# A change to a kernel

A Trainium2 kernel in Tile. Each change is traced through the code before it is run; then its result is given, and at the end why.

## The inputs

From the reference program:

~~~python
D_MODEL = 1024
BATCH = 1
SEQ = 1024
DEPTH = 1
N_META = 16
BLOCK = 128
PAD = BLOCK - N_META
WINDOW = 128
A_HEADS = 8
A_KV_HEADS = 2
A_HEAD_DIM = 64
B_HEADS = 8
B_HEAD_DIM = 64
B_Q_RANK = 256
B_KV_RANK = 128
IDX_HEADS = 4
IDX_DIM = 64
TOPK_MAX = 256
N_BUCKETS = 32
MAX_DISTANCE = 128
TOTAL_HEADS = A_HEADS + B_HEADS
D_FF = -(-8 * D_MODEL // (3 * 256)) * 256
EPS = 1e-6
NEG = -1e30
IN_WIDTHS = (A_HEADS * A_HEAD_DIM, A_KV_HEADS * A_HEAD_DIM, A_KV_HEADS * A_HEAD_DIM,
             B_Q_RANK, B_KV_RANK, IDX_HEADS * IDX_DIM, IDX_DIM, IDX_HEADS, 2 * D_MODEL)
IN_SPLITS = tuple(sum(IN_WIDTHS[:i + 1]) for i in range(len(IN_WIDTHS) - 1))
D_IN = sum(IN_WIDTHS)
kernel_name = "hybrid_gated_swa_sink_dsa_mla_block"
_drawn_inputs = setup_inputs
def setup_inputs(seed: int = 0) -> dict:
    key = jax.random.key(seed)
    ks = jax.random.split(key, 24)
    f32 = jnp.float32
    def dense(k, shape, fan_in):
        return jax.random.normal(k, shape, f32) * (fan_in ** -0.5)
    def gain(k, shape):
        return 1.0 + 0.05 * jax.random.normal(k, shape, f32)
    return {
        "x": jax.random.normal(ks[0], (BATCH, SEQ, D_MODEL), f32),
        "meta_tokens": jax.random.normal(ks[1], (N_META, D_MODEL), f32),
        "attn_norm_g": gain(ks[2], (DEPTH, D_MODEL)),
        "w_in": dense(ks[3], (DEPTH, D_MODEL, D_IN), D_MODEL),
        "b_gates": 0.02 * jax.random.normal(ks[4], (DEPTH, 2 * D_MODEL), f32),
        "q_norm_g": gain(ks[5], (DEPTH, B_Q_RANK)),
        "kv_norm_g": gain(ks[6], (DEPTH, B_KV_RANK)),
        "w_uq": dense(ks[7], (DEPTH, B_Q_RANK, B_HEADS * B_HEAD_DIM), B_Q_RANK),
        "w_uk": dense(ks[8], (DEPTH, B_KV_RANK, B_HEADS, B_HEAD_DIM), B_KV_RANK),
        "w_uv": dense(ks[9], (DEPTH, B_KV_RANK, B_HEADS, B_HEAD_DIM), B_KV_RANK),
        "idx_k_ln_g": gain(ks[10], (DEPTH, IDX_DIM)),
        "idx_k_ln_b": 0.02 * jax.random.normal(ks[11], (DEPTH, IDX_DIM), f32),
        "sinks": 0.5 * jax.random.normal(ks[12], (DEPTH, A_HEADS), f32),
        "rel_bias": 0.2 * jax.random.normal(ks[13], (N_BUCKETS, TOTAL_HEADS), f32),
        "w_branch_a": dense(ks[14], (DEPTH, A_HEADS * A_HEAD_DIM, D_MODEL), A_HEADS * A_HEAD_DIM),
        "w_branch_b": dense(ks[15], (DEPTH, B_HEADS * B_HEAD_DIM, D_MODEL), B_HEADS * B_HEAD_DIM),
        "w_out": dense(ks[16], (DEPTH, D_MODEL, D_MODEL), D_MODEL),
        "ffn_norm_g": gain(ks[17], (DEPTH, D_MODEL)),
        "w_ffn_gate": dense(ks[18], (DEPTH, D_MODEL, D_FF), D_MODEL),
        "w_ffn_up": dense(ks[19], (DEPTH, D_MODEL, D_FF), D_MODEL),
        "w_ffn_down": dense(ks[20], (DEPTH, D_FF, D_MODEL), D_FF),
        "final_norm_g": gain(ks[21], (D_MODEL,)),
    }
def setup_inputs(seed=0):
    import zlib
    import numpy as np
    out = dict(_drawn_inputs(seed))
    spreads = {}
    factors = {'attn_norm_g': 3.31,
     'b_gates': 8.0,
     'q_norm_g': 8.0,
     'kv_norm_g': 7.14,
     'idx_k_ln_g': 5.895,
     'idx_k_ln_b': 8.0,
     'sinks': 64.0,
     'rel_bias': 2.898,
     'ffn_norm_g': 6.502}
    for name, (base, spread) in spreads.items():
        noise = np.random.default_rng([zlib.crc32(name.encode()), seed]).standard_normal(out[name].shape)
        drawn = base * np.exp(spread * noise) if base else spread * noise
        out[name] = jnp.asarray(drawn.astype(out[name].dtype))
    for name, factor in factors.items():
        out[name] = (out[name] * factor).astype(out[name].dtype)
    return out
~~~

## The kernel

This version passes the check below. Parts that the changes do not touch are left out, as marked.

~~~python
from contextlib import ExitStack, nullcontext
import numpy as np
import concourse.bass as bass
from concourse import mybir
from concourse.masks import make_identity
F32 = mybir.dt.float32
F32R = mybir.dt.float32r
BF = mybir.dt.bfloat16
I32 = mybir.dt.int32
U16 = mybir.dt.uint16
AF = mybir.ActivationFunctionType
ALU = mybir.AluOpType
AX = mybir.AxisListType
PSUM = bass.MemoryType.PSUM
DRAM = bass.MemoryType.DRAM
P = 128
D = 1024
KC = D // P
T = 1024
NB = T // P
NM = 16
C = NM + T
FF = 2816
NF = FF // P
# ... lines 25 to 33 left out
WINOGRAD = {"m1": ("11", "11", None, ((0, 0, ALU.add),)), "m2": ("12", "21", None, ((0, 0, ALU.add),)),
# ... lines 35 to 39 left out
NTH = 5
# ... lines 41 to 53 left out
ONP = (("p", 2), ("dp", 1), ("dp", 1), ("dp", 1), ("p", 2), ("p", 2), ("p", 2), ("p", 2))
WA = dict(tag="wa", unit=512, bufs=4)
ORDER = [(0, 1, 2, 3)] + [(3, 2, 1, 0)] * 2 + [(0, 1, 3, 2)]
# ... lines 57 to 73 left out
def block_kernel(tc, nc, I, out):
    es = ExitStack()
    with es:
        dr = es.enter_context(tc.tile_pool(name="dr", bufs=1, space=DRAM))
        const = es.enter_context(tc.tile_pool(name="const", bufs=1))
        Program(tc, nc, I, out, dr, const).run()
class Program:
    def __init__(self, tc, nc, I, out, dr, const):
        self.tc, self.nc, self.I, self.out, self.dr, self.const = tc, nc, I, out, dr, const
        self.ps_es = ExitStack()
        self.tensor_insts = []
        self.turn = False
    def psum(self, mm, sp, tp, pv, gp=0):
        self.ps_es.close()
        for name, n in (("mm", mm), ("sp", sp), ("tp", tp), ("pv", pv), ("gp", gp)):
            if n:
                pool = self.ps_es.enter_context(self.tc.tile_pool(name=name, bufs=n, space=PSUM, reuse_waits="tile"))
                setattr(self, name, pool)
    def pool(self, name, bufs=1, side=None):
        return self.tc.tile_pool(name=name, bufs=bufs, side=side, reuse_waits="tile")
    def split(self, ps, hi, lo, scale=None, lo_pool=False):
        nc = self.nc
        if scale is None:
            nc.scalar.copy(hi, ps)
        else:
            nc.scalar.activation(hi, ps, AF.Copy, scale=scale)
        if lo_pool:
            nc.gpsimd.tensor_sub(lo, ps, hi.bitcast(F32))
        elif scale is None:
            nc.vector.tensor_sub(lo, ps, hi.bitcast(F32))
        else:
            nc.vector.scalar_tensor_tensor(lo, ps, scale, hi.bitcast(F32), op0=ALU.mult, op1=ALU.subtract)
# ... lines 106 to 129 left out
    def weights(self, pool, src, tag="w", unit=UNIT, raw_bufs=2, bufs=None, lo_dve=False, size=None, raw_pool=None):
# ... lines 131 to 133 left out
        p, kc = srcs[0].shape[:2]
# ... lines 135 to 137 left out
        for k0 in range(0, kc, per):
            kn = min(per, kc - k0)
            t = []
            for nm, dt, bf in zip(tags, (F32R, F32R, F32), (bufs, bufs, raw_bufs)):
                tl = (raw_pool if raw_pool and dt == F32 else pool).tile([p, size or unit], dt, name=nm, tag=nm, bufs=bf)
# ... lines 143 to 151 left out
    def matmul(self, *args, **kw):
        mm = self.nc.tensor.matmul(*args, **kw)
        self.tensor_insts.append(mm.ins)
        return mm
    def transpose(self, *args):
        mm = self.nc.tensor.transpose(*args)
        self.tensor_insts.append(mm.ins)
        return mm
    def mm3(self, ps, terms, after=None, start=True, stop=True, **kw):
        n = len(terms)
        for i, (lh, ll, rh, rl) in enumerate(terms):
            for k, (a, b) in enumerate(((lh, rh), (lh, rl), (ll, rh))):
                first = next(after) if after else None
                with self.tc.issue_after(first) if first else nullcontext():
                    mm = self.matmul(ps, a, b, start=start and i + k == 0, stop=stop and i == n - 1 and k == 2, **kw)
        return mm.ins
# ... lines 168 to 174 left out
        for _ in range(3):
# ... lines 176 to 184 left out
    def setup(self, tmp):
        nc, I, const = self.nc, self.I, self.const
# ... lines 187 to 195 left out
        raw = tmp.tile([rows, P], F32, name="vraw")
# ... lines 197 to 207 left out
        pt = self.tp.tile([P, 512], F32, name="tp", tag="tp")
# ... lines 209 to 219 left out
        pt = self.tp.tile([P, 512], F32, name="tp", tag="tp")
        nc.tensor.transpose(pt[:, :2], self.ln, self.ident[:2, :2])
        nc.vector.tensor_copy(self.lnT, pt[:, :2])
    def bias_tables(self, tmp):
        nc, I = self.nc, self.I
# ... lines 225 to 236 left out
    def load_bias(self, dst, k, h=0):
        src = self.bias_dram[k][:, :, :]
        skew = bass.AP(tensor=src.tensor, offset=src.offset + 127 + NT * h, ap=[[8 * NT - 1, P], [NT, dst.shape[1]], [1, 256]])
        self.nc.sync.dma_start(dst, skew)
    def phase1(self):
        nc, I = self.nc, self.I
# ... lines 243 to 249 left out
        self.ob_dram, self.ya_dram, self.gate_dram = [
            [[self.dr.tile([P, 512], F32, name=f"{nm}_dram{h}{c}") for c in range(n)] for h in range(2)]
# ... lines 252 to 262 left out
        self.xh = [[self.xhp.tile([P, 512], F32R, name=nm, tag=nm, bufs=8) for nm in ("oh", "ol")] for _ in range(KC)]
# ... lines 264 to 302 left out
    def load_x(self, xp):
        nc, I = self.nc, self.I
# ... lines 305 to 313 left out
    def load_index_weights(self):
        nc, src = self.nc, self.win(1152, 324)
# ... lines 316 to 323 left out
    def norm_x(self, xp):
        nc, I = self.nc, self.I
# ... lines 326 to 332 left out
        for half in range(2):
            blocks = list(range(4 * half, 4 * half + 4)) + ([NB] if half == 0 else [])
            ss = st[half]
# ... lines 336 to 358 left out
                pt = self.tp.tile([P, 512], F32, name="tp", tag="tp")
# ... lines 360 to 367 left out
    def x_parts(self, k, c):
        first = NM + 512
# ... lines 370 to 377 left out
    def indexer(self, ip):
        nc, I = self.nc, self.I
# ... lines 380 to 388 left out
            ps = self.mm.tile([P, 512], F32, name="ps", tag="ps")
# ... lines 390 to 399 left out
            pt = self.tp.tile([P, 512], F32, name="tp", tag="tp")
# ... lines 401 to 404 left out
        NBP = NB + 1
# ... lines 406 to 421 left out
            pt = self.tp.tile([P, 512], F32, name="tp", tag="tp")
# ... lines 423 to 430 left out
        ring = ((self.sp, "s"), (self.tp, "tp"), (self.mm, "ps"), (self.sp, "s"), (self.tp, "tp"), (self.mm, "ps"),
                (self.pv, "pv"))
        for j in range(1, NB):
            W = width(j)
            iqt = iqts[j]
            for h in range(4):
                r = wk.tile([P, C], F32, name="relu", tag="relu", bufs=2)
                for at, n in pieces(W):
                    pp, tg = ring[self.alt % len(ring)]
# ... lines 440 to 461 left out
    def proj_tokens(self, lp):
        nc = self.nc
        NBP = NB + 1
# ... lines 465 to 467 left out
        ss = lp.tile([P, 2 * NBP], F32, name="ssq")
        nc.vector.memset(ss, 1.0)
        for part in range(2):
# ... lines 471 to 473 left out
            for b in list(range(NB)) + ([NB] if part else []):
# ... lines 475 to 477 left out
                src = ps[:n, 256 - n0:256]
# ... lines 479 to 486 left out
    def latents(self, lp):
        nc, raw = self.nc, self.lraw
# ... lines 489 to 491 left out
        for bs in ([NB], [0, 1, 2, 3], [4, 5, 6, 7]):
# ... lines 493 to 498 left out
            for c in range(c0, 3):
                pt = self.tp.tile([P, 512], F32, name="tp", tag="tp")
# ... lines 501 to 503 left out
                dst = self.ck if c == 2 else [t[:, c] for t in self.qn]
# ... lines 505 to 509 left out
    def stored(self, lp, ps, dst, scale=None):
# ... lines 511 to 517 left out
    def sparse_inputs(self, lp):
        I, ck, qn = self.I, self.ck, self.qn
# ... lines 520 to 541 left out
    def feature_cols(self, ps, w, wcols, lo, n, after=None):
# ... lines 543 to 562 left out
    def window_setup(self, ap):
        nc = self.nc
        NBP = NB + 1
# ... lines 566 to 571 left out
        raw = ap.tile([P, NBP * P], F32, name="kraw", tag="kraw", bufs=1).rearrange("p (b h d) -> p b h d", b=NBP, h=2)
        for n, bs in ((P, slice(0, NB)), (NM, slice(NB, NBP))):
            nc.sync.dma_start(raw[:n, bs].rearrange("p b h d -> p b (h d)"), self.wv_dram[:n, bs])
            nc.scalar.copy(va[:n, bs, :, 0, :], raw[:n, bs])
# ... lines 576 to 582 left out
    def stacked(self, pool, dst, src):
        nc = self.nc
        raw = pool.tile([P, (NB + 1) * P], F32, name="kraw", tag="kraw", bufs=1)[:, :C]
        self.doubled(raw, src)
        nc.scalar.copy(dst, raw)
        nc.vector.tensor_sub(dst[64:], raw[64:], dst[64:].bitcast(F32))
    def window_queries(self, g, u):
        nc, ap = self.nc, self.ap
        raw = ap.tile([P, 4, 256], F32, name="qraw", tag="qraw", bufs=1)
        for m in range(2):
            src = self.wq_dram[2 * g + m][u // 2][:, 256 * (u % 2):256 * (u % 2) + 256]
            self.doubled(raw[:, 2 * m:2 * m + 2], src.rearrange("(e d) q -> d e q", e=2))
        hi, lo = ap.tile([P, 4, 256], F32R, name="qhi", tag="qhi", bufs=2), self.qlo_a[u % 2]
        nc.scalar.copy(hi, raw)
        nc.gpsimd.tensor_sub(lo[:64], raw[:64], hi[:64].bitcast(F32))
        return hi, lo
    def window_block(self, g, b, accp):
# ... lines 600 to 603 left out
        qc = slice(P * (b % 2), P * (b % 2) + P)
# ... lines 605 to 607 left out
        nm = ap.tile([P, 4], F32, name="nma", tag="nma", bufs=3)
        for hp in range(2):
            ps = self.sp.tile([P, 512], F32, name="s", tag="s")
            for e in range(2):
                h = 2 * hp + e
# ... lines 613 to 615 left out
                nc.vector.tensor_tensor_reduce(out=pr[:, h, :W], in0=s, in1=self.bt_a[:, 4 * g + h, 256 - W:], scale=-1.0,
                                               scalar=self.nsink[:, 4 * g + h:4 * g + h + 1], op0=ALU.add, op1=ALU.min,
                                               accum_out=nm[:, h:h + 1])
        es = ap.tile([P, 4], F32, name="esa", tag="esa", bufs=3)
        su = ap.tile([P, 4], F32, name="sua", tag="sua", bufs=3)
        nc.vector.tensor_add(es, self.sink[:, 4 * g:4 * g + 4], nm)
        nc.scalar.activation(es, es, AF.Exp)
        for h in range(4):
            nc.scalar.activation(pr[:, h, :W], pr[:, h, :W], AF.Exp, bias=nm[:, h:h + 1], scale=-1.0, accum_out=su[:, h:h + 1])
# ... lines 625 to 630 left out
        for i, (blk, at, n) in enumerate(tiles):
            pt = self.tp.tile([P, 512], F32, name="tp", tag="tp")
# ... lines 633 to 638 left out
            self.split(pt[:n], t[0][:n], t[1][:n])
# ... lines 640 to 645 left out
    def merge_heads(self, acc, o):
        nc = self.nc
        a = acc.rearrange("p (c e) q -> p c e q", e=2)
        for e in range(2):
            d = o[64 * e:64 * e + 64]
            nc.scalar.copy(d, a[64:, :, e, :])
            nc.vector.tensor_add(d, a[:64, :, e, :], d)
    def select_topk(self, ap):
# ... lines 654 to 662 left out
        def count(op, at, src, out=cnt):
            for j in rows:
                nc.vector.tensor_scalar(self.mask[j], src[j], at[:, j - 1:j], None, op0=op, op1=ALU.add, accum_out=out[:, j - 1:j])
# ... lines 666 to 674 left out
        for j in rows:
            half = self.mask[j].bitcast(U16)
            src = self.scores[j].bitcast(U16).rearrange("p (n e) -> p n e", e=2)[:, :, 0]
            nc.gpsimd.tensor_scalar(half, src, sign[:, j - 1:j], base[:, j - 1:j], op0=ALU.mult, op1=ALU.add)
# ... lines 679 to 702 left out
    def gates(self, *cuts):
# ... lines 704 to 707 left out
        marks = iter(marks)
        for c in range(16):
            w = self.gate_weights(c) if c else self.gate_w
            for half in range(2 if c < 16 - LATE else 1):
                self.gate(c, half, w, marks, 2 * c + half >= MMG)
    def gate(self, c, half, w, marks, both=False):
        nc = self.nc
        b0 = self.col["b_gates"]
        self.turn = not self.turn
        pool, tag = (self.mm, "ps") if both and self.turn else (self.gp, "gps")
        ps = pool.tile([P, 512], F32, name=tag, tag=tag)
        self.feature_cols(ps, w, slice(0, P), NM + 512 * half, 512, marks)
        t = self.wg.tile([P, 512], F32, name="gt", tag="gt", bufs=2)
        nc.scalar.activation(t, ps, AF.Tanh, scale=0.5, bias=self.vec[:, b0 + c:b0 + c + 1])
        nc.gpsimd.tensor_scalar(t, t, 0.5, 0.5, op0=ALU.mult, op1=ALU.add)
        nc.sync.dma_start(self.gate_dram[half][c], t)
    def phase_b(self):
        nc, I = self.nc, self.I
        self.psum(0, *BP, 1, 1)
        self.marks = []
        with self.pool("kv", side="right") as kvp, self.pool("slb", side="right") as wp:
# ... lines 729 to 731 left out
            first = self.queries(wp, 0, ORDER[0][0], qlo[0])
# ... lines 733 to 740 left out
            for pr in range(4):
                kb, vb = kv
                bt = wp.tile([P, 2, 256], F32, name="bt_b", tag="bt_b", bufs=2)
                self.load_bias(bt, 1, 2 * pr)
                for i, sb in enumerate(ORDER[pr]):
                    q = self.queries(wp, pr, sb, qlo[i % 2]) if pr + i else first
                    self.sparse_block(wp, pr, sb, q, kb, vb, pm, bt)
# ... lines 748 to 752 left out
            self.branch_b(0, self.wg, iter([self.marks[min(len(self.marks) - 1, int(len(self.marks) * a))] for a in at]))
        self.mask_es.close()
    def keys_values(self, kvp, pr):
# ... lines 756 to 760 left out
        raw = kvp.tile([P, NB, 2, 64], F32, name="vraw", tag="vraw", bufs=1)
        wc = slice(P * pr, P * pr + P)
        nc.sync.dma_start(raw.rearrange("p b h d -> p b (h d)"), self.bv_dram[:, :NB, wc])
        nc.scalar.copy(vb[:, :, :, 0, :], raw)
        nc.vector.tensor_sub(vb[:, :, :, 1, :], raw, vb[:, :, :, 0, :].bitcast(F32))
        raw = kvp.tile([64, 64], F32, name="mraw", tag="mraw", bufs=1)
        for e in range(2):
            r = slice(32 * e, 32 * e + NM)
            nc.sync.dma_start(raw[r], self.bv_dram[:NM, NB, P * pr + 64 * e:P * pr + 64 * e + 64])
            v = self.vm[pr % 2][r, e]
            nc.scalar.copy(v[:, :64], raw[r])
            nc.gpsimd.tensor_sub(v[:, 64:], raw[r], v[:, :64].bitcast(F32))
        return kb, vb
    def queries(self, wp, pr, sb, lo):
        nc = self.nc
        raw = wp.tile([P, 2, 256], F32, name="qraw", tag="qraw", bufs=2)
        src = self.bq_dram[pr][sb // 2][:, 256 * (sb % 2):256 * (sb % 2) + 256]
        self.doubled(raw, src.rearrange("(e d) q -> d e q", e=2))
        hi = wp.tile([P, 2, 256], F32R, name="qhi", tag="qhi", bufs=2)
        nc.scalar.copy(hi, raw)
        nc.vector.tensor_sub(lo[:64], raw[:64], hi[:64].bitcast(F32))
        return hi, lo
    def sparse_block(self, wp, pr, sb, q, kb, vb, pm, bt):
# ... lines 784 to 788 left out
        for e in range(2):
            for par in range(2):
                p = prs[par, e] = wp.tile([P, C], F32, name="pb", tag="pb", bufs=NPB)
                self.softmax_row(wp, 2 * sb + par, q, e, P * par, kb, bt, p,
                                 pmq[:, par, 32 * e:32 * e + NM], rs[:, par, e:e + 1])
        self.weighted_values(wp, pr, sb, prs, pmq, rs, vb, pm)
    def softmax_row(self, wp, j, q, h, qc, kb, bt, p, pmq, rs):
# ... lines 796 to 800 left out
        nc.gpsimd.tensor_add(near[:, 256 - nw:], bt[:, h, 256 - nw:], self.mask[j][:, W - nw:])
        init = -LOW
        for at, n in pieces(W):
            ps = self.sp.tile([P, 512], F32, name="s", tag="s")
# ... lines 805 to 807 left out
            for lo, hi, add in ((0, far, self.mask[j][:, at:at + far]), (max(far, 0), n, near[:, 256 - nw:])):
                if hi > lo:
                    nc.vector.tensor_tensor_reduce(out=p[:, at + lo:at + hi], in0=ps[:, lo:hi], in1=add, scale=-1.0, scalar=init,
                                                   op0=ALU.add, op1=ALU.min, accum_out=st[:, 0:1])
                    init = st[:, 0:1]
        nc.scalar.activation(p[:, :W], p[:, :W], AF.Exp, bias=st[:, 0:1], scale=-1.0, accum_out=rs)
        nc.gpsimd.tensor_scalar(pmq, p[:, :NM], 1.0, 1.0, op0=ALU.mult, op1=ALU.mult)
    def weighted_values(self, bp2, pr, sb, prs, pmq, rs, vb, pm):
# ... lines 816 to 821 left out
        nc.gpsimd.tensor_scalar(rb, rs.unsqueeze(3).to_broadcast([P, 2, 2, 64]), 1.0, 1.0, op0=ALU.mult, op1=ALU.mult)
        pt = self.tp.tile([P, 512], F32, name="tp", tag="tp")
# ... lines 824 to 826 left out
        self.split(pt[:64, :256], pmt[0][:64], pmt[1][:64])
        rt = bp2.tile([P, 256], F32, name="rt", tag="rt", bufs=2)
        nc.scalar.copy(rt, pt[:, 256:])
        for e in range(2):
            for r in range(0, 2 * sb + 2, 2):
                last = r == 2 * sb
                pt = self.tp.tile([P, 512], F32, name="tp", tag="tp")
                slots = [(r, 0), (r, 1), (r + 1, 1)] if last else [(r, 0), (r, 1), (r + 1, 0), (r + 1, 1)]
                for i, (rr, par) in enumerate(slots):
                    mm = nc.tensor.transpose(pt[:, P * i:P * i + P], prs[par, e][:, NM + P * rr:NM + P * rr + P], self.ident)
                    self.marks += [mm.ins] if i == len(slots) - 1 else []
                n = P * len(slots)
                t = [bp2.tile([P, 512], F32R, name=nm, tag=nm, bufs=3) for nm in ("pth", "ptl")]
                self.split(pt[:, :n], t[0][:, :n], t[1][:, :n])
                for i in range(2):
                    v = vb[:, r + i, e].rearrange("p o d -> p (o d)")
                    for k in range(2):
                        if last and i:
                            mm = nc.tensor.matmul(acc[:, e, P:], v, t[k][:, 256:384], start=False, stop=False)
                        else:
                            mm = nc.tensor.matmul(acc[:, e, :], v, t[k][:, 256 * i:256 * i + 256], start=r + i + k == 0, stop=False)
                        self.marks.append(mm.ins)
# ... lines 849 to 854 left out
    def load_o(self, pool, src, raw_bufs, bufs=8, lo_pool=True, ring=None):
        out = []
        for c in range(4):
            nm = "wa_raw" if ring else "oraw"
            raw = pool.tile([P, 512], F32, name=nm, tag=nm, bufs=raw_bufs)
            self.nc.sync.dma_start(raw, src[c])
            hi, lo = [(ring or pool).tile([P, 512], F32R, name=nm, tag=nm, bufs=bufs) for nm in ("oh", "ol")]
            self.split(raw, hi, lo, lo_pool=lo_pool)
            out.append((hi, lo))
        return out
    def out_weights(self, pool, nh, lo_dve=False):
        return self.weights(pool, self.I["w_out"][0][:, 512 * nh:512 * nh + 512].rearrange("(k p) n -> p k n", p=P), lo_dve=lo_dve)
    def branch_a(self):
        nc, I = self.nc, self.I
        n = LATE * KC * 3
        marks = iter([self.marks[int(len(self.marks) * LEND * (i - LFREE) / (n - LFREE))] if i >= LFREE else None for i in range(n)])
        for c in range(16 - LATE, 16):
            self.gate(c, 1, self.gate_weights(c), marks)
        pool = self.wg
        o = [self.load_o(pool, [self.oa_dram[half][:, c] for c in range(4)], 2, lo_pool=False, ring=self.xhp) for half in range(2)]
        n = KC * 2 * 4 * 3
        b0 = BSP[0]
        marks = iter([self.marks[int(len(self.marks) * (b0 + (BSP[1] - b0) * i / n))] for i in range(n)])
        for m in range(KC):
            w = self.weights(pool, I["w_branch_a"][0][:, P * m:P * m + P].rearrange("(k p) n -> p k n", p=P), raw_pool=pool, unit=512, bufs=WB)
            for half in range(2):
                hc = slice(512 * half, 512 * half + 512)
                ps = self.gp.tile([P, 512], F32, name="gps", tag="gps")
                self.mm3(ps, [(*w[k], *o[half][k]) for k in range(4)],
# ... lines 884 to 887 left out
                nc.scalar.copy(t, ps)
                nc.gpsimd.tensor_mul(t, t, g)
                nc.sync.dma_start(self.ya_dram[half][m], t)
    def branch_b(self, half, gp, marks=None):
        nc, I, pool = self.nc, self.I, self.wg
        o = self.load_o(pool, self.ob_dram[half], 2, lo_pool=False, ring=gp if half else self.xhp, bufs=4 if half else 8)
        banks = ((self.gp, "gps"), (self.tp, "tp"), (self.sp, "s"), (self.tp, "tp"), (self.sp, "s"))
        for at, m in enumerate(HALF1 if half else range(KC)):
            if half == 0 or m < KC - WB:
                self.wb[m] = self.weights(pool, I["w_branch_b"][0][:, P * m:P * m + P].rearrange("(k p) n -> p k n", p=P), raw_pool=pool, unit=512, bufs=WB)
            w = self.wb[m]
            y, g = [gp.tile([P, 512], F32, name=nm, tag=nm, bufs=GB if half else 2) for nm in ("gt", "ga")]
            nc.sync.dma_start(g, self.gate_dram[half][8 + m])
            self.mixed_in = nc.sync.dma_start(y, self.ya_dram[half][m]).ins
            bank, tag = banks[m % len(banks) if half else 0]
            ps = bank.tile([P, 512], F32, name=tag, tag=tag)
            self.mm3(ps, [(*w[k], *o[k]) for k in range(4)], marks)
            if half:
                nc.vector.tensor_mul(g, g, ps)
                nc.vector.tensor_add(self.X[f"2{m // 4 + 1}"][:, m % 4], y, g)
                self.load_out_weights(at)
            else:
                nm = ("oh", "ol")[m % 2]
                self.mixed.append(self.xhp.tile([P, 512], F32, name=nm, tag=nm, bufs=8))
                nc.vector.tensor_mul(g, g, ps)
                nc.gpsimd.tensor_add(self.mixed[m], y, g)
    def load_out_weights(self, at):
        for name in WOUT_AT.get(at, ()):
            i, j = int(name[0]) - 1, int(name[1]) - 1
            src = self.I["w_out"][0][512 * i:512 * i + 512, 512 * j:512 * j + 512].rearrange("(k p) n -> p k n", p=P)
            with self.tc.issue_after(self.mixed_in):
# ... lines 919 to 928 stand in the diff
            nc.scalar.copy(X[f"1{m // 4 + 1}"][:, m % 4], self.mixed[m])
        with self.pool("merge", side="right") as gp:
# ... lines 931 to 951 stand in the diff
                    self.norm_transposed(self.pending.pop(0))
        self.pending = []
        banks = lambda name: [(self.sp if name in ("m2", "m5") else self.mm).tile(
            [P, 512], F32, name="s" if name in ("m2", "m5") else "ps", tag="s" if name in ("m2", "m5") else "ps") for _ in range(4)]
        self.winograd(X, W, 4, ("m1", "m5", "m6", "m3", "m2", "m7", "m4"), banks, nc.vector, nc.gpsimd, done)
        while self.pending:
            self.norm_transposed(self.pending.pop(0))
        mes.close()
    def winograd(self, a, b, kc, order, banks, seng, teng, done=None):
        nc = self.nc
        a, b, sums = dict(a), dict(b), {}
        def combine(eng, d, name, dst, x, y, op):
            for k in range(kc):
                eng.tensor_tensor(d[dst][:, k], d[x][:, k], d[y][:, k], op=op)
            d[name] = d[dst]
        sub, plus = ALU.subtract, ALU.add
        for at, name in enumerate(order):
            if name == "m5":
                combine(seng, a, "s1", "21", "21", "22", plus)
                combine(teng, b, "t1", "12", "12", "11", sub)
            elif name == "m6":
                combine(seng, a, "s2", "s1", "s1", "11", sub)
                combine(teng, b, "t2", "t1", "22", "t1", sub)
            elif name == "m3":
                combine(seng, a, "s3", "11", "22", "s2", sub)
                combine(teng, b, "t3", "11", "t2", "11", sub)
                combine(seng, a, "s4", "s2", "12", "s2", sub)
                combine(teng, b, "t4", "t2", "t2", "21", sub)
            an, bn, old, to = WINOGRAD[name]
            ps4 = sums[name] = sums[old] if old else banks(name)
            ops = []
            rows = name == "m4" and done
            for k in range(kc):
                ops.append((self.parts(a[an][:, k], self.fwp, ("fhl",), 4, False), self.parts(b[bn][:, k], self.rp, ("th", "tl"), NTH, True)))
            for k, i in [(k, i) for i in range(4) for k in range(kc)] if rows else [(k, i) for k in range(kc) for i in range(4)]:
                c = slice(P * i, P * i + P)
                x, y = ops[k]
                self.mm3(ps4[i], [(x[0][:, c], x[1][:, c], *y)], start=not old and k == 0, stop=k == kc - 1, skip_group_check=bool(old))
                if k < kc - 1:
                    continue
                for half, nh, op in to:
                    h = self.h1[:, 4 * half + i, 512 * nh:512 * nh + 512]
# ... lines 994 to 999 stand in the diff
        self.nc.scalar.activation(junk, self.h1[:, b, 512 * nh:512 * nh + 512], AF.Square, accum_out=ss)
    def row_scale(self, b):
        nc = self.nc
        t = self.hp.tile([P, 3], F32, name="rh", tag="rh", bufs=4)
        v, y, z = [t[:, k:k + 1] for k in range(3)]
        nc.vector.tensor_scalar(v, self.ss[:, b, :1], self.ss[:, b, 1:], D * EPS, op0=ALU.add, op1=ALU.add)
        yi = y.bitcast(I32)
        nc.vector.tensor_scalar(yi, v.bitcast(I32), 1, None, op0=ALU.logical_shift_right)
        nc.vector.tensor_scalar(yi, yi, -1.0, float(0x5F3759DF), op0=ALU.mult, op1=ALU.add)
        for s in (1, 2, 16):
            nc.vector.scalar_tensor_tensor(z, y, y, v, op0=ALU.mult, op1=ALU.mult)
            self.scaled_dve = nc.vector.scalar_tensor_tensor(y, z, -3.0 * s * s, y, op0=ALU.add, op1=ALU.mult).ins
        return y
    def norm_scaled(self, b):
        nc = self.nc
        r = self.row_scale(b)
        x = self.xs[b] = self.hp.tile([P, D], F32, name="xs", tag="xs", bufs=2)
        self.scaled_act = nc.scalar.activation(x, self.h1[:, b, :], AF.Copy, scale=r).ins
    def norm_transposed(self, b):
        nc, x = self.nc, self.xs[b]
        gcol = self.col["ffn_norm_g"]
        for kh in range(2):
            pt = self.sp.tile([P, 512], F32, name="s", tag="s")
            for k in range(4):
                nc.tensor.transpose(pt[:, P * k:P * k + P], x[:, 512 * kh + P * k:512 * kh + P * k + P], self.ident)
            g = self.vec[:, gcol + 4 * kh:gcol + 4 * kh + 4]
            dst = self.B[f"{kh + 1}{b // 4 + 1}"]
            nc.vector.tensor_mul(dst[:, :, P * (b % 4):P * (b % 4) + P], pt.rearrange("p (k t) -> p k t", k=4),
                                 g.unsqueeze(2).to_broadcast([P, 4, P]))
    def phase_ffn(self):
        nc, I = self.nc, self.I
# ... lines 1031 to 1038 stand in the diff
            e.tensor_sub(cut["t1"], cut["12"], cut["11"])
# ... lines 1040 to 1056 stand in the diff
            hi, lo = t[:, 0], t[:, 1]
        else:
# ... lines 1059 to 1113 stand in the diff
            for a, nm in zip(raws, ("w_ffn_gate", "w_ffn_up")):
                r = wp.tile([P, 4, 256], F32, name="fr", tag="fr", bufs=4)
                with self.tc.issue_after(self.mixed_in) if q == 0 else nullcontext():
                    nc.sync.dma_start(r, I[nm][0][512 * kh:512 * kh + 512, 256 * q:256 * q + 256].rearrange("(k p) n -> p k n", p=P))
                for i in range(2):
                    a[f"{i + 1}{kh + 1}"] = r[:, :, P * i:P * i + P]
        def weight(a, name):
            if name == "s2":
                t = wp.tile([P, 2, 4, P], F32, name="fs", tag="fs", bufs=2)
                a["s1"], a["s2"] = t[:, 0], t[:, 1]
                nc.vector.tensor_add(a["s1"], a["21"], a["22"])
                nc.vector.tensor_sub(a["s2"], a["s1"], a["11"])
            elif name == "s3":
                a["s3"] = a["s1"]
                nc.vector.tensor_sub(a["s3"], a["11"], a["21"])
            elif name == "s4":
                a["s4"] = a["s2"]
                nc.vector.tensor_sub(a["s4"], a["12"], a["s2"])
            t = wp.tile([P, 2, 4, P], F32R, name="fhl", tag="fhl", bufs=4)
            hi, lo = t[:, 0], t[:, 1]
# ... lines 1134 to 1182 stand in the diff
def bucket_onehot():
    d = np.maximum(255 - np.arange(NT), 0)
    half = NBUCK // 2
    large = half + (np.log(np.maximum(d, 1).astype(np.float32) / half) / np.float32(np.log(128 / half)) * (NBUCK - half)).astype(np.int32)
    b = np.where(d < half, d, np.minimum(large, NBUCK - 1))
    hot = np.zeros((NBUCK, 2, NT), np.float32)
    hot[b, :, np.arange(NT)] = 1.0
    hot[NBUCK - 1, 1, :] -= 1.0
    return hot
def kernel(**inputs):
    import concourse.bacc as bacc
    import concourse.tile as tile
    from concourse.bass_utils import run_bass_kernel_spmd
    nc = bacc.Bacc("TRN2", target_bir_lowering=False, num_devices=1)
    arrays = {name: np.ascontiguousarray(inputs[name]) for name in _INS}
    arrays["c_hot"] = bucket_onehot()
    I = {k: nc.dram_tensor(f"in_{k}", a.shape, mybir.dt.from_np(a.dtype), kind="ExternalInput").ap() for k, a in arrays.items()}
    out = nc.dram_tensor("out_y", (1, T, D), F32, kind="ExternalOutput").ap()
    with tile.TileContext(nc, schedule_with_timeline_sim=True) as tc:
        block_kernel(tc, nc, I, out)
    r = run_bass_kernel_spmd(nc, [{f"in_{k}": a for k, a in arrays.items()}], core_ids=[0])
    return r.results[0]["out_y"]
~~~

## The check

Each version is built for the chip and then run in the instruction-level simulator with its race detector on. The run must end, and the outputs must be finite and agree with the reference within bounds. A version can fail by a data race, a semaphore race, a deadlock, NaN or inf, wrong values, a read of memory that it has not written, or a refusal by the build. The simulator fills memory that was never written with NaN and refuses most reads of bytes that still belong to an earlier tile. Tile gives a tile its slot at its first write; tiles of one tag take their slots in the order in which the code first writes them, while other ready work may be reordered; a deadlock over slots is found when the kernel is built.

## Change 1, to the kernel above

~~~diff
--- before.py
+++ after.py
@@ -919,10 +919,12 @@
                 self.nc.sync.dma_start(self.W[name], src)
     def phase_mix(self):
         nc, I = self.nc, self.I
-        self.h_es = ExitStack()
+        self.act_dram = {nm: [self.dr.tile([P, 512], F32, name=f"act{nm}_{k}") for k in range(NF // 2)]
+                         for nm in ("11", "12", "22", "s1", "s2", "s3", "s4")}
+        self.h1_dram = [self.dr.tile([P, D], F32, name=f"h1_dram{b}") for b in range(NB)]
+        self.f_es, mes = ExitStack(), ExitStack()
         self.B, self.xs = {}, {}
-        mes = ExitStack()
-        self.fwp = self.h_es.enter_context(self.pool("fwp"))
+        self.fwp = self.f_es.enter_context(self.pool("fwp"))
         xp = mes.enter_context(self.pool("mixed"))
         X, W = self.X, self.W = [{ij: xp.tile([P, 4, 512], F32, name=f"{nm}{ij}") for ij in ("11", "12", "21", "22")} for nm in "xw"]
         for m in range(KC):
@@ -931,21 +933,20 @@
             self.branch_b(1, gp)
         self.xh_es.close()
         self.psum(4, 4, 0, 0)
-        hp = self.hp = self.h_es.enter_context(self.pool("h1", side="right"))
-        self.h1 = hp.tile([P, NB, D], F32, name="h1")
-        self.ss = hp.tile([P, NB, 2], F32, name="ss")
+        bp = self.f_es.enter_context(self.pool("fb", side="right"))
+        for ij in ("11", "21", "12", "22"):
+            self.B[ij] = bp.tile([P, 4, 512], F32, name=f"hb{ij}", tag=f"b{ij}", bufs=1)
+        self.bp = bp
+        hp = mes.enter_context(self.pool("h1", side="right"))
+        self.open_h1(hp)
         for b in range(NB):
             with self.tc.issue_after(self.mixed_in):
                 nc.sync.dma_start(self.h1[:, b, :], I["x"][0][P * b:P * b + P, :])
-        for ij in ("11", "21"):
-            self.B[ij] = hp.tile([P, 4, 512], F32, name=f"hb{ij}")
-        self.rp = self.h_es.enter_context(self.pool("ring", side="right"))
-        self.B["22"] = self.rp.tile([P, 4, 512], F32, name="b22")
-        self.b12_es = ExitStack()
-        self.B["12"] = self.b12_es.enter_context(self.pool("b12", side="right")).tile([P, 4, 512], F32, name="b12")
+        self.rp = mes.enter_context(self.pool("ring", side="right"))
         def done(b, nh):
             self.squares(b, nh)
             if nh == 0:
+                nc.sync.dma_start(self.h1_dram[b], self.h1[:, b, :])
                 self.norm_scaled(b)
                 self.pending.append(b)
                 if len(self.pending) > 1:
@@ -994,6 +995,10 @@
                     nc.vector.tensor_tensor(h, h, ps4[i], op=op)
                     if done and (name, half, nh) in (("m3", 0, 1), ("m2", 0, 0), ("m7", 1, 1), ("m4", 1, 0)):
                         done(4 * half + i, nh)
+    def open_h1(self, hp):
+        self.hp = hp
+        self.h1 = hp.tile([P, NB, D], F32, name="h1")
+        self.ss = hp.tile([P, NB, 2], F32, name="ss")
     def squares(self, b, nh):
         ss = self.ss[:, b, nh:nh + 1]
         junk = self.hp.tile([P, 512], F32, name="sq", tag="sq", bufs=1)
@@ -1031,8 +1036,12 @@
         es = ExitStack()
         tp = es.enter_context(self.pool("tok"))
         B = self.B
-        for nm in ("t1", "t2", "t3", "t4"):
+        for nm in ("t1", "t2", "t4"):
             B[nm] = tp.tile([P, 4, 512], F32, name=f"b{nm}", tag=f"b{nm}", bufs=1)
+        self.Bhi = {nm: tp.tile([P, 4, 512], F32R, name=f"h{nm}", tag=f"h{nm}", bufs=1) for nm in ("11", "21", "t2", "t1", "t3", "22", "t4")}
+        self.Blo = {}
+        self.places = iter(((tp, "spare"), (self.bp, "b11"), (self.bp, "b21"), (tp, "bt2"), (tp, "bt1"), (self.bp, "b12"), (self.bp, "b22")))
+        B["t3"] = B["12"]
         for at, n in CUTS:
             cut = {nm: B[nm][:, :, at:at + n] for nm in B}
             e = nc.gpsimd if at < 128 else nc.vector
@@ -1040,17 +1049,25 @@
             e.tensor_sub(cut["t2"], cut["22"], cut["t1"])
             nc.gpsimd.tensor_sub(cut["t3"], cut["22"], cut["12"])
             nc.gpsimd.tensor_sub(cut["t4"], cut["21"], cut["t2"])
-        self.b12_es.close()
         ap = es.enter_context(self.pool("act"))
-        for q in range(0, NF // 2 - 1, 2):
-            a = {ij: ap.tile([P, 2, 512], F32, name=f"a{ij}", tag=f"a{ij}", bufs=1) for ij in ("11", "12", "21", "22")}
-            self.ffn_hidden(ap, q, B, {ij: t[:, 0] for ij, t in a.items()})
-            self.ffn_hidden(ap, q + 1, B, {ij: t[:, 1] for ij, t in a.items()})
-            self.ffn_down(ap, q, a)
-        self.ffn_last(tp, ap, NF // 2 - 1, B)
+        for q in range(NF // 2):
+            self.ffn_hidden(ap, q)
         es.close()
-        self.h_es.close()
+        self.f_es.close()
+        with self.pool("down") as dp, self.pool("h2", side="right") as hp:
+            self.open_h1(hp)
+            self.ffn_down(dp)
         self.ps_es.close()
+    def operand(self, name):
+        nc, hi = self.nc, self.Bhi[name]
+        if name not in self.Blo:
+            raw = self.B[name]
+            pool, tag = next(self.places)
+            lo = self.Blo[name] = pool.tile([P, 4, 512], F32R, name=f"l{name}", tag=tag, bufs=1)
+            for k in range(4):
+                nc.scalar.copy(hi[:, k], raw[:, k])
+                (nc.gpsimd if k == 3 else nc.vector).tensor_sub(lo[:, k], raw[:, k], hi[:, k].bitcast(F32))
+        return hi, self.Blo[name]
     def parts(self, src, ring, tags, bufs, lo_pool):
         if len(tags) == 1:
             t = ring.tile([P, 2, 512], F32R, name=tags[0], tag=tags[0], bufs=bufs)
@@ -1059,55 +1076,7 @@
             hi, lo = [ring.tile([P, 512], F32R, name=t, tag=t, bufs=bufs) for t in tags]
         self.split(src, hi, lo, lo_pool=lo_pool)
         return hi, lo
-    def ffn_down(self, ap, q, a):
-        nc = self.nc
-        w = [ap.tile([P, 2, D], F32, name=f"wd{i}", tag=f"wd{i}", bufs=1) for i in range(2)]
-        for i in range(2):
-            for k in range(2):
-                r = P * (2 * (q + k) + i)
-                nc.sync.dma_start(w[i][:, k], self.I["w_ffn_down"][0][r:r + P, :])
-        b = {f"{i + 1}{j + 1}": w[i][:, :, 512 * j:512 * j + 512] for i in range(2) for j in range(2)}
-        def banks(name):
-            pool, tag = (self.sp, "s") if name in ("m5", "m2") else (self.mm, "ps")
-            return [pool.tile([P, 512], F32, name=tag, tag=tag) for _ in range(4)]
-        self.winograd(a, b, 2, ("m1", "m5", "m6", "m3", "m7", "m4", "m2"), banks, nc.vector, nc.gpsimd)
-    def ffn_last(self, tp, ap, q, B):
-        nc = self.nc
-        act = [[ap.tile([P, 2, 512], F32R, name=f"act{h}{k}", tag=f"a{h + 1}{k + 1}", bufs=1) for k in range(2)] for h in range(2)]
-        self.ffn_hidden(ap, q, B, None, act)
-        wt = [ap.tile([P, 2, D], F32R, name=f"wl{k}", tag=f"wd{k}", bufs=1) for k in range(2)]
-        wd = []
-        for i in range(2):
-            raw = self.fwp.tile([P, D], F32, name="fr", tag="fr", bufs=4)
-            nc.sync.dma_start(raw, self.I["w_ffn_down"][0][P * (2 * q + i):P * (2 * q + i) + P, :])
-            hi, lo = [t[:, i] for t in wt]
-            nc.scalar.copy(hi, raw)
-            nc.gpsimd.tensor_sub(lo, raw, hi.bitcast(F32))
-            wd.append((hi, lo))
-        fin = [tp.tile([P, 2, D], F32, name=f"fin{k}", tag=f"bt{k + 1}", bufs=1) for k in range(3)]
-        nc.sync.dma_start(fin[0][:, 0, :], self.I["final_norm_g"].unsqueeze(0).to_broadcast([P, D]))
-        nc.gpsimd.tensor_scalar(fin[0][:, 0, :], fin[0][:, 0, :], -1.0 / 256, 1.0, op0=ALU.mult, op1=ALU.mult)
-        for b in (4, 5, 6, 7, 0, 1, 2, 3):
-            half, bc = b // 4, slice(P * (b % 4), P * (b % 4) + P)
-            for nh in range(2):
-                nc_ = slice(512 * nh, 512 * nh + 512)
-                ps = self.sp.tile([P, 512], F32, name="s", tag="s")
-                self.mm3(ps, [(act[half][0][:, i, bc], act[half][1][:, i, bc], wd[i][0][:, nc_], wd[i][1][:, nc_])
-                              for i in range(2)])
-                h = self.h1[:, b, nc_]
-                nc.vector.tensor_add(h, ps, h)
-                self.squares(b, nh)
-            r = self.row_scale(b)
-            y = fin[1 + b // 2 % 2][:, b % 2, :]
-            for nh in range(0, 2, ONP[b][1]):
-                c = slice(512 * nh, 512 * nh + 512 * ONP[b][1])
-                if ONP[b][0][nh] == "p":
-                    nc.scalar.activation(y[:, c], self.h1[:, b, c], AF.Copy, scale=r)
-                    nc.gpsimd.tensor_mul(y[:, c], y[:, c], fin[0][:, 0, c])
-                else:
-                    nc.vector.scalar_tensor_tensor(y[:, c], self.h1[:, b, c], r, fin[0][:, 0, c], op0=ALU.mult, op1=ALU.mult)
-                nc.sync.dma_start(self.out[0, P * b:P * b + P, c], y[:, c])
-    def ffn_hidden(self, ap, q, B, raw, act=None):
+    def ffn_hidden(self, ap, q):
         nc, I, wp = self.nc, self.I, self.fwp
         raws = [{}, {}]
         for kh in range(2):
@@ -1134,49 +1103,135 @@
             nc.scalar.copy(hi, a[name])
             nc.gpsimd.tensor_sub(lo, a[name], hi.bitcast(F32))
             return hi, lo
-        def product(wname, bname):
+        def product(wname, bname, banks=None):
             w = [weight(a, wname) for a in raws]
-            self.turn = not self.turn
-            pool, tag = (self.sp, "s") if self.turn else (self.mm, "ps")
-            banks = [pool.tile([P, 512], F32, name=tag, tag=tag) for _ in range(2)]
+            first = banks is None
+            if first:
+                self.turn = not self.turn
+                pool, tag = (self.sp, "s") if self.turn else (self.mm, "ps")
+                banks = [pool.tile([P, 512], F32, name=tag, tag=tag) for _ in range(2)]
+            hi, lo = self.operand(bname)
             for k in range(4):
-                hi = self.rp.tile([P, 512], F32R, name="th", tag="th", bufs=NTH)
-                lo = self.rp.tile([P, 512], F32R, name="tl", tag="tl", bufs=NTH)
-                late = q == 0 and bname == "21"
-                with self.tc.issue_after(self.scaled_act) if late else nullcontext():
-                    nc.scalar.copy(hi, B[bname][:, k])
-                with self.tc.issue_after(self.scaled_dve) if late and k < 3 else nullcontext():
-                    (nc.gpsimd if k == 3 else nc.vector).tensor_sub(lo, B[bname][:, k], hi.bitcast(F32))
                 for ps, (wh, wl) in zip(banks, w):
-                    self.mm3(ps, [(wh[:, k], wl[:, k], hi, lo)], start=k == 0, stop=k == 3)
+                    self.mm3(ps, [(wh[:, k], wl[:, k], hi[:, k], lo[:, k])], start=first and k == 0, stop=k == 3,
+                             skip_group_check=not first)
             return banks
-        def temp():
-            return [ap.tile([P, 512], F32, name="ft", tag="ft", bufs=8) for _ in range(2)]
-        def added(x, banks, out=None):
-            out = out or temp()
+        def copies(banks):
+            out = [ap.tile([P, 512], F32, name="ft", tag="ft", bufs=8) for _ in range(2)]
             for k in range(2):
-                nc.vector.tensor_add(out[k], banks[k], x[k])
+                nc.scalar.copy(out[k], banks[k])
             return out
-        def swiglu(pair, half, i):
-            gate, up = pair
-            nc.scalar.activation(gate, gate, AF.Silu)
-            dst = raw[f"{half + 1}{i + 1}"] if raw else gate
-            nc.vector.tensor_mul(dst, gate, up)
-            if act:
-                self.split(gate, act[half][0][:, i], act[half][1][:, i])
-        self.turn = True
-        p = product("11", "11")
-        p1 = temp()
-        for k in range(2):
-            nc.scalar.copy(p1[k], p[k])
-        swiglu(added(p1, product("12", "21")), 0, 0)
-        u2 = added(p1, product("s2", "t2"))
-        p5 = product("s1", "t1")
-        u4 = added(u2, p5)
-        u3 = added(u2, product("s3", "t3"), u2)
-        swiglu(added(u3, p5), 1, 1)
-        swiglu(added(u4, product("s4", "22"), u4), 1, 0)
-        swiglu(added(u3, product("22", "t4"), u3), 0, 1)
+        def added(x, banks):
+            for k in range(2):
+                nc.vector.tensor_add(x[k], banks[k], x[k])
+            return x
+        act = {}
+        def swiglu(pair, name, gate=None):
+            g = gate or pair[0]
+            nc.scalar.activation(g, pair[0], AF.Silu)
+            act[name] = ap.tile([P, 512], F32, name=f"a{name}", tag=f"a{name}", bufs=1)
+            nc.vector.tensor_mul(act[name], pair[1], g)
+            if name != "21":
+                nc.sync.dma_start(self.act_dram[name][q], act[name])
+        x = product("11", "11")
+        p1 = copies(x)
+        swiglu(added(p1, product("12", "21")), "11")
+        product("s2", "t2", x)
+        u2 = copies(x)
+        y = product("s1", "t1")
+        p5 = copies(y)
+        product("s3", "t3", x)
+        swiglu(added(p5, x), "22")
+        product("s4", "22", y)
+        swiglu(added(u2, y), "12")
+        product("22", "t4", x)
+        swiglu(x, "21", ap.tile([P, 512], F32, name="ft", tag="ft", bufs=8))
+        s1, s2, s4 = [ap.tile([P, 512], F32, name=nm, tag=nm, bufs=1) for nm in ("s1", "s2", "s4")]
+        nc.vector.tensor_add(s1, act["21"], act["22"])
+        nc.vector.tensor_sub(s2, s1, act["11"])
+        nc.vector.tensor_sub(act["21"], act["11"], act["21"])
+        nc.vector.tensor_sub(s4, act["12"], s2)
+        for nm, t in (("s1", s1), ("s2", s2), ("s3", act["21"]), ("s4", s4)):
+            nc.sync.dma_start(self.act_dram[nm][q], t)
+    def ffn_down(self, dp):
+        nc, I, kc = self.nc, self.I, NF // 2
+        b = {}
+        src = {}
+        def load(ij):
+            i, j = int(ij[0]) - 1, int(ij[1]) - 1
+            b[ij] = [dp.tile([P, 512], F32, name=f"wd{ij}_{k}", tag=f"wd{ij}_{k}", bufs=1) for k in range(kc)]
+            src[ij] = [I["w_ffn_down"][0][P * (2 * k + i):P * (2 * k + i) + P, 512 * j:512 * j + 512] for k in range(kc)]
+        def split(src, hi, lo, pool):
+            nc.scalar.copy(hi, src)
+            (nc.gpsimd if pool else nc.vector).tensor_sub(lo, src, hi.bitcast(F32))
+        fin = [dp.tile([P, 2, D], F32, name=f"fin{k}", tag=f"fin{k}", bufs=1) for k in range(2)]
+        gain = dp.tile([P, D], F32, name="gain")
+        sums = {}
+        for name in ("m1", "m5", "m6", "m3", "m7", "m2", "m4"):
+            an, bn, old, to = WINOGRAD[name]
+            fresh = {"m1": "11", "m5": "12", "m6": "22", "m2": "21"}.get(name)
+            if fresh:
+                load(fresh)
+            last = name == "m4"
+            ops = []
+            pool, tag = (self.sp, "s") if name in ("m5", "m2") else (self.mm, "ps")
+            ps4 = sums[name] = sums[old] if old else [pool.tile([P, 512], F32, name=tag, tag=tag) for _ in range(4)]
+            for k in range(kc):
+                x = dp.tile([P, 512], F32, name="da", tag="da", bufs=6)
+                nc.sync.dma_start(x, self.act_dram[an][k])
+                if fresh:
+                    nc.sync.dma_start(b[fresh][k], src[fresh][k])
+                e = nc.gpsimd if k % 2 else nc.vector
+                if name == "m5":
+                    e.tensor_sub(b["12"][k], b["12"][k], b["11"][k])
+                elif name == "m6":
+                    e.tensor_sub(b["12"][k], b["22"][k], b["12"][k])
+                elif name == "m7":
+                    e.tensor_sub(b["11"][k], b["12"][k], b["11"][k])
+                elif name == "m4":
+                    e.tensor_sub(b["12"][k], b["12"][k], b["21"][k])
+                y = b[{"t1": "12", "t2": "12", "t3": "11", "t4": "12"}.get(bn, bn)][k]
+                if last:
+                    xh, xl, yh, yl = [dp.tile([P, 512], F32R, name=f"{nm}_{k}", tag=tg, bufs=1)
+                                      for nm, tg in (("xh", f"wd11_{k}"), ("xl", f"wd22_{k}"), ("yh", f"wd21_{k}"),
+                                                     ("yl", f"wd12_{k - 1}" if k else "spare"))]
+                else:
+                    xh, xl, yh, yl = [dp.tile([P, 512], F32R, name=nm, tag=nm, bufs=4) for nm in ("xh", "xl", "yh", "yl")]
+                split(x, xh, xl, False)
+                split(y, yh, yl, True)
+                ops.append((xh, xl, yh, yl))
+            if name == "m5":
+                for t in range(NB):
+                    nc.sync.dma_start(self.h1[:, t, :], self.h1_dram[t])
+            if name == "m7":
+                nc.sync.dma_start(gain, I["final_norm_g"].unsqueeze(0).to_broadcast([P, D]))
+                nc.gpsimd.tensor_scalar(gain, gain, -1.0 / 256, 1.0, op0=ALU.mult, op1=ALU.mult)
+            for k, i in [(k, i) for i in range(4) for k in range(kc)] if last else [(k, i) for k in range(kc) for i in range(4)]:
+                c = slice(P * i, P * i + P)
+                xh, xl, yh, yl = ops[k]
+                self.mm3(ps4[i], [(xh[:, c], xl[:, c], yh, yl)], start=not old and k == 0, stop=k == kc - 1, skip_group_check=bool(old))
+                if k < kc - 1:
+                    continue
+                for half, nh, op in to:
+                    t = 4 * half + i
+                    h = self.h1[:, t, 512 * nh:512 * nh + 512]
+                    nc.vector.tensor_tensor(h, h, ps4[i], op=op)
+                    if (name, half, nh) in (("m3", 0, 1), ("m2", 0, 0), ("m7", 1, 1), ("m4", 1, 0)):
+                        self.squares(t, nh)
+                        if nh == 0:
+                            self.final(t, fin[t // 2 % 2][:, t % 2, :], gain)
+    def final(self, b, y, gain):
+        nc = self.nc
+        r = self.row_scale(b)
+        mode, n = ONP[(b + 4) % 8]
+        for nh in range(0, 2, n):
+            c = slice(512 * nh, 512 * nh + 512 * n)
+            if mode[nh] == "p":
+                nc.scalar.activation(y[:, c], self.h1[:, b, c], AF.Copy, scale=r)
+                nc.gpsimd.tensor_mul(y[:, c], y[:, c], gain[:, c])
+            else:
+                nc.vector.scalar_tensor_tensor(y[:, c], self.h1[:, b, c], r, gain[:, c], op0=ALU.mult, op1=ALU.mult)
+            nc.sync.dma_start(self.out[0, P * b:P * b + P, c], y[:, c])
 _INS = ["x", "meta_tokens", "attn_norm_g", "w_in", "b_gates", "q_norm_g", "kv_norm_g", "w_uq", "w_uk", "w_uv",
         "idx_k_ln_g", "idx_k_ln_b", "sinks", "rel_bias", "w_branch_a", "w_branch_b", "w_out", "ffn_norm_g",
         "w_ffn_gate", "w_ffn_up", "w_ffn_down", "final_norm_g"]
~~~

### Trace

1. The diff, hunk by hunk.
- phase_mix: adds DRAM tiles `act_dram` (7 names × 11) and `h1_dram` (8). `f_es` now holds `fwp` and the new right-side pool `fb` (tags b11, b21, b12, b22). `h1` and `ring` move into `mes`. `done` stores h1 rows to DRAM.
- open_h1: sets `self.hp`, `self.h1` and `self.ss`.
- phase_ffn: `Bhi` (7 tiles), `Blo` placed through `places`, and t3 built in place in 12. Hidden passes run q = 0..10, then `ffn_down` runs once in pools `down` and `h2`.
- operand: splits each B operand once.
- ffn_hidden: accumulates several products in the same PSUM banks and stores the activations in DRAM.
- ffn_down and final: a new Winograd pass over 11 k-tiles.

2. mix space. fwp is 40 KiB (fr 16, fs 8, fhl 16), mixed 64, fb 32, h1 with sq and xs 42, ring 20: 198 KiB. The old layout held 40 + 64 + (42 + 16) + (20 + 8) + 8 = 198 KiB, so there is no growth.

3. FFN space. fb 32, tok 24 + 56 + 8 = 88, act 16 + 8 + 6 = 30, fwp 40: 190 KiB plus const. Down: wd 88, da 12, x/y 32, spare 2, fin 16, gain 4, h2 about 34: 188 KiB. The SBUF page of the Trainium skill puts the usable room near 208 KiB. The const lines are left out; nothing printed shows an overflow.

4. Do the `places` slots free in order? The operand order is 11, 21, t2, t1, t3, 22, t4.
- The lo of 21 takes b11. Raw 11 was last read by `operand("11")` and the t1 cut.
- The lo of t2 takes b21, after operand 21 and the t4 cut.
- The lo of t1 takes bt2 and the lo of t3 takes bt1; each raw tile is already split.
- The lo of 22 takes b12, which held raw t3, and the lo of t4 takes b22.
For q = 1..10, `if name not in self.Blo` skips every raw read. No slot waits on a later reader. This closes.

5. Is t3 in place safe? `cut["t3"]` is `cut["12"]`; t1 reads 12 earlier in the same trip over that column range, and Tile orders that read before the write. The t4 cut reads 21 and t2 only. Closed.

6. Hidden PSUM. x takes two banks of one pool and y two of the other, since `self.turn` flips at each fresh product. Later products use `start=False`; the first product set the bits with `start` at k = 0, so the PSUM page's rule gives adds. Algebra:
- x = M1, then M1+M6 = U2, then U2+M7 = U3, then U3+M4.
- y = M5, then M5+M3.
- `added(p5, x)` is C22 and `added(u2, y)` is C12.
`tensor_mul(act[name], pair[1], g)` has one PSUM input, which is legal.

7. Which names do these results take? Hidden weights are `a[f"{i + 1}{kh + 1}"]` with i the feature block, and B is indexed by contraction half, then token half. So C12 is feature block 0, token half 1. The removed code wrote it with `swiglu(added(u4, product("s4", "22"), u4), 1, 0)` into `raw[f"{half + 1}{i + 1}"]`, which is "21". The new line is `swiglu(added(u2, y), "12")`. Likewise the t4 result (token half 0, feature block 1) was "12" and is now "21".

8. Could the down pass use the transposed naming? m2 is ("12", "21"). Its weight `src["21"]` has i = 1, rows P·(2k+1), so its partner must hold feature block 1. `act_dram["12"]` holds feature block 0 of token half 1, and the result lands in half 0. s1 = act21 + act22 then sums both token halves of one feature block. The products do not form the down projection: finite, wrong values on every schedule.

9. Down weights. m5: b12 = B12 − B11 = T1. m6: B22 − T1 = T2. m7: T2 − B11 = B22 − B12 = T3. m4: T2 − B21, the usual sign. m4's slots wd11_k, wd22_k and wd21_k, plus wd12_{k−1}, take tiles whose last readers (m7's split, m3's split, the m4 subtraction, the previous yl source) come earlier. No cycle here.

10. Who writes the new h1 before its first read? `self.open_h1(hp)` makes a fresh tile in pool `h2`; nothing is written there. The load is `if name == "m5": for t in range(NB): nc.sync.dma_start(self.h1[:, t, :], self.h1_dram[t])`. The loop starts with m1, whose table entry is `"m1": ("11", "11", None, ((0, 0, ALU.add),))`, so `to` is not empty.

11. Run m1. At i = 0, k = 10, `if k < kc - 1` fails (10 < 10 is false). The loop over `to` gives half 0, nh 0, t = 0, and `nc.vector.tensor_tensor(h, h, ps4[i], op=op)` reads h1[:, 0, 0:512]. The same happens for i = 1, 2, 3. None of these 4 × 512 columns has been written through this tile.

12. Could the load be hoisted? The DMA writes bytes that the m1 add reads and writes earlier in program order, so Tile keeps it after the add. The load later overwrites the result, dropping M1 from that quarter. The memory holds either the leftovers of a closed right-side pool or fill; no line gives it h1 data.

13. Remaining places. `h1_dram[b]` is stored when nh == 0, the point where `norm_scaled(b)` reads the whole row. `final` indexes fin by t // 2 % 2 and t % 2, four rows in rotation, with Tile ordering the reuse. The `21` activation is overwritten as s3 only after s1 has read it.

14. Weighing. Two faults are certain on every schedule: the swapped activation names, seen only at output comparison, and the m1 adds reading an h1 tile whose load comes only under m5. The unwritten read is met during the run, before any comparison. The forecast is a failed check by reading memory not written for that tile, with wrong values behind it.

Verdict before the run: it reads memory that it has not written, or goes out of bounds (chance of passing: 3 in 100).

### Result

The version read memory that it had not written, or went out of bounds.

~~~text
RuntimeError: Attempt to read data for sbuf tensor h1_12583 (id: 1773) accessed memory that's potentially conflicting with
  - xs_9380 (line 1021, 
~~~

## Trying a fix

Steps 10 to 12 hold: h1_12583 is the `h2` tile, read by m1's add before m5's load. Its unwritten bytes last belonged to xs_9380, allocated on line 1021; the message is cut there. The load belongs under m1. Steps 7 and 8 require swapping activation names.

~~~diff
--- before.py
+++ after.py
@@ -1144,7 +1144,7 @@
         swiglu(added(p5, x), "22")
         product("s4", "22", y)
-        swiglu(added(u2, y), "12")
+        swiglu(added(u2, y), "21")
         product("22", "t4", x)
-        swiglu(x, "21", ap.tile([P, 512], F32, name="ft", tag="ft", bufs=8))
+        swiglu(x, "12", ap.tile([P, 512], F32, name="ft", tag="ft", bufs=8))
         s1, s2, s4 = [ap.tile([P, 512], F32, name=nm, tag=nm, bufs=1) for nm in ("s1", "s2", "s4")]
         nc.vector.tensor_add(s1, act["21"], act["22"])
@@ -1201,5 +1201,5 @@
                 split(y, yh, yl, True)
                 ops.append((xh, xl, yh, yl))
-            if name == "m5":
+            if name == "m1":
                 for t in range(NB):
                     nc.sync.dma_start(self.h1[:, t, :], self.h1_dram[t])
~~~

All eight row loads now precede the first add in program order, so m1 reads written data and its sum survives. Names become token half, then feature block, which matches m2 and the s combinations. No tile or byte is added. The earlier loads could alter slot scheduling around the eleven splits, and left-out table entries could hide another numerical fault; both seem less likely than a pass. Chance of passing: 86 in 100.

The patched version passed the check.

The run confirms that the two mends together are enough for the simulator's check; it was not run on a chip. The patch cures the unwritten read and keeps the rest of the change. The eight row loads now stand with m1, so holding them back until m5 is given up. The name swap was never tested alone: the first run stopped before any comparison, so its need rests on the code's algebra.

## Why change 1 failed

The check's text gives the deciding rule: most reads of bytes that still belong to an earlier tile are refused. Before the change, one `h1` tile lasted from the mix into the down pass and was loaded from `x` before its first add.

The second fault's rule comes from the code: an activation block's name gives its token half, then its feature block, as the removed `raw[f"{half + 1}{i + 1}"]` did.

A chip would be harmed too (not run): by the code's order the m5 load overwrites the m1 sums, so M1 is lost from rows 0 to 511, columns 0 to 511.

The trace in hindsight. The forecast was right. Steps 10 and 11 decided it. One sentence of step 6 is false: the fresh `product("12", "21")` flips `self.turn` between x and y, so x and y take two banks each of the same pool and that product takes two of the other; `self.psum(4, 4, 0, 0)` gives each pool four banks, so the forecast does not change. The counts hold on recounting: 198 KiB for the mix, 190 for the hidden phase and 188 for the down pass.

The result settles step 12's doubt about what the bytes hold: they still belong to a tile of the closed right-side pool. The second fault, the swapped activation names of steps 7 and 8, could not show in the failing run, which stopped before its outputs were compared.

Step 3 leaves the const pool open because its lines are left out, and step 9 rests on table entries that are left out. The patched version passed with both untouched.

To carry over. When a change moves a running sum into a fresh tile that is reloaded from DRAM, find the first loop trip that accumulates into the tile and check that the reload stands before it. When code that fills blocks by computed index is replaced by literal names, work out each index pair again.
